# A change to a kernel

A Trainium2 kernel in Tile for eight cores. Each change is traced through the code before it is run; then its result is given, and at the end why.

## The inputs

From the reference program:

~~~python
D_MODEL = 1024
BATCH = 1
SEQ = 512
DEPTH = 1
CHUNK = 64
MEM_LEN = 256
NORM_EPS = 1e-6
GN_EPS = 1e-5
LRU_W = 512
LRU_BLOCKS = 8
LRU_BW = LRU_W // LRU_BLOCKS
CONV_W = 4
LRU_C = 8.0
CA_HEADS = 8
CA_HD = 64
CA_PREV = 8
CA_BAND = (CA_PREV + 1) * CHUNK
REL_CLIP = 128
RET_HEADS = 8
RET_HD = 64
RET_VD = 64
DIFF_HEADS = 4
DIFF_HD = 64
DIFF_VD = 2 * DIFF_HD
Q_BLOCK = 128
MX_HEADS = 4
MX_HD = 128
N_GROUPS = 4
EXP_PER_GROUP = 8
N_EXPERTS = N_GROUPS * EXP_PER_GROUP
TOP_K = 2
D_EXPERT = 512
MOE_BLOCK = 256
N_BRANCH = 4
BRANCH_W = 512
SPLIT_WIDTHS = (
    LRU_W, LRU_W,
    CA_HEADS * CA_HD, CA_HEADS * CA_HD, CA_HEADS * CA_HD,
    RET_HEADS * RET_HD, RET_HEADS * RET_HD, RET_HEADS * RET_VD, RET_HEADS * RET_VD,
    DIFF_HEADS * 2 * DIFF_HD, DIFF_HEADS * 2 * DIFF_HD, DIFF_HEADS * DIFF_VD,
    N_BRANCH * D_MODEL,
)
IN_COLS = sum(SPLIT_WIDTHS)
kernel_name = "hybrid_lru_chunkattn_retention_diffattn_hmoe"
~~~

The reference program's inputs, by name, type and shape, before any split over the cores:

~~~text
x: bfloat16 [1, 512, 1024]
mem: bfloat16 [1, 256, 1024]
norm_mix: bfloat16 [1, 1024]
w_in: bfloat16 [1, 1024, 10240]
conv_w: bfloat16 [1, 4, 512]
conv_b: bfloat16 [1, 512]
lru_wa: bfloat16 [1, 8, 64, 64]
lru_ba: bfloat16 [1, 512]
lru_wx: bfloat16 [1, 8, 64, 64]
lru_bx: bfloat16 [1, 512]
lru_lambda: bfloat16 [1, 512]
ca_rel_bias: bfloat16 [1, 8, 257]
diff_lambda: bfloat16 [1, 4, 64]
diff_subln: bfloat16 [1, 128]
w_branch: bfloat16 [1, 4, 512, 1024]
w_out: bfloat16 [1, 1024, 1024]
norm_mem: bfloat16 [1, 1024]
mem_norm: bfloat16 [1024]
w_mq: bfloat16 [1, 1024, 512]
w_mk: bfloat16 [1, 1024, 512]
w_mv: bfloat16 [1, 1024, 512]
w_mo: bfloat16 [1, 512, 1024]
norm_ffn: bfloat16 [1, 1024]
w_group: bfloat16 [1, 1024, 4]
b_group: bfloat16 [1, 4]
w_router: bfloat16 [1, 1024, 32]
b_router: bfloat16 [1, 32]
w1: bfloat16 [1, 32, 1024, 512]
w3: bfloat16 [1, 32, 1024, 512]
w2: bfloat16 [1, 32, 512, 1024]
final_norm: bfloat16 [1024]
~~~

## The kernel

This version passes the check below. Parts that the changes do not touch are left out, as marked.

~~~python
import numpy as np
import ml_dtypes
import concourse.bass as bass
from concourse import mybir
BF = mybir.dt.bfloat16
FH = mybir.dt.float16
F32 = mybir.dt.float32
U32 = mybir.dt.uint32
ALU = mybir.AluOpType
ACT = mybir.ActivationFunctionType
AX = mybir.AxisListType
ALLC = ("core_a", "core_b", "hbm")
GROUPS = [list(range(8))]
NEG = -1.0e30
CAP = 72
LOW = min(CAP, 64)
PAIR = 128
NXB = -(-(512 - LOW) // LOW)
def input_shard_spec():
    return {
        "conv_w": (None, None, ALLC),
        "conv_b": (None, ALLC),
# ... lines 23 to 52 left out
def kernel(tc, ins, outs):
    nc = tc.nc
    cb_d, pc_d = _consts(nc)
    V, S, G, PE = nc.vector, nc.scalar, nc.gpsimd, nc.tensor
    mm = PE.matmul
    def stt(out, in0, scalar, in1, op0, op1, **kw):
        return V.scalar_tensor_tensor(out, in0, scalar, in1, op0, op1, **kw)
    with tc.sbuf_pool(name="base", bufs=1) as base, \
         tc.sbuf_pool(name="arena", bufs=1) as ar, \
         tc.psum_pool(name="ps", bufs=6) as pp:
        def ps(shape, dt=F32):
            return pp.tile(shape, dt, tag="ps", bufs=6, name="ps")
        def warm(n):
            pw = ps([128, 512])
            for _ in range(n):
                mm(pw[:], wz[:, 0:128], wz[:])
        def T(shape, dt, name):
            return base.tile(shape, dt, name=name)
        KB = 1024
        class Region:
            def __init__(self, start, size):
                self.start, self.end, self.cur = start, start + size, start
            def __call__(self, shape, dt, name, bufs=1, tag=None):
                n = int(np.prod(shape[1:])) * mybir.dt.size(dt)
                n = (n + 31) // 32 * 32
                o = self.cur
                self.cur += n * bufs
                assert self.cur <= self.end, (name, self.cur, self.end)
                return ar.tile(shape, dt, name=name, tag=tag or name, bufs=bufs, offset=o)
        RB = Region(0, 64 * KB)
# ... lines 83 to 90 left out
        def load_up(reg, e, a=None):
            a = a or reg([128, 8, 1024], BF, f"w13_{e}")
            c = reg([128, 4, 1024], BF, f"w2_{e}")
            nc.sync.dma_start(out=a[:, :, 0:512], in_=ins["w1"][0, e].rearrange("(k p) n -> p k n", p=128))
            nc.sync.dma_start(out=a[:, :, 512:1024], in_=ins["w3"][0, e].rearrange("(k p) n -> p k n", p=128))
            ew[e] = (a, c)
        def load_down(e, k0=0, k1=4):
            nc.sync.dma_start(out=ew[e][1][:, k0:k1], in_=ins["w2"][0, e, 128 * k0:128 * k1].rearrange("(k p) n -> p k n", p=128))
        def load_expert(reg, e, a=None):
            load_up(reg, e, a)
            load_down(e)
# ... lines 102 to 113 left out
        dlam = T([128, 4, 64], BF, "dlam")
        mh = T([128, 8], F32, "mh")
        nlam = T([128, 1], F32, "nlam")
        xmy = T([64, 1024], BF, "xmy")
# ... lines 118 to 123 left out
        thr = T([128, 16], F32, "thr")
        it32 = T([128, 96], F32, "it32")
        ith = T([128, 4, CAP], FH, "ith")
        sy = T([128, 8, 3, 64], FH, "sy")
# ... lines 128 to 132 left out
        G_MEM, G_FFN, G_FIN = 0, 8, 16
        CB, CS = 64 * KB, 100 * KB
        if True:
            RX = Region(CB, 16 * KB)
            R1 = Region(CB + 16 * KB, CS - 16 * KB)
            RL = Region(CB, 16 * KB)
            Q = R1
            ET = mybir.EngineType
# ... lines 141 to 161 left out
            V.memset(wz[:], 0.0)
            V.memset(mh[:], -0.5)
            V.memset(onesf[:], 1.0)
            V.memset(junk[:], 1.0)
# ... lines 166 to 193 left out
            frd = nc.dram_tensor("frow_d", [640], BF)
            off = dict(ax=0, ag=512, bq=1024, bk=1536, bv=2048, cq=2560, ck=3072, cv=3584, cg=4096, dq=4608, dk=5120, dv=5632, g=6144)
            def wsl(start, n):
                return ins["w_in"][0, :, bass.ds(start, n)].rearrange("(k p) n -> p k n", p=128)
# ... lines 198 to 204 left out
            def load2(wt, lo, hi):
                nc.sync.dma_start(out=wt[:, :, 0:64], in_=wsl(pid * 64 + off[lo], 64))
                nc.sync.dma_start(out=wt[:, :, 64:128], in_=wsl(pid * 64 + off[hi], 64))
# ... lines 208 to 216 left out
            def rstd_pow(out, ssum, n, eps):
                t = base.tile(list(ssum.shape), F32, tag="rsm", bufs=4, name="rsm")
                V.tensor_scalar(t[:], ssum, 1.0 / n, eps, ALU.mult, ALU.add)
                G.tensor_tensor(out, t[:], mh[0:ssum.shape[0], 0:ssum.shape[1]], ALU.pow)
            xn = RX([128, 4, 1024], FH, "xn")
            ssx = Q([128, 4], F32, "ssx")
            rx = Q([128, 4], F32, "rx")
            for t in range(4):
                if t % 2 == 1:
                    S.activation(xn[:, t], xin[:, t], ACT.Square, accum_out=ssx[:, t:t + 1])
                else:
                    stt(xn[:, t], xin[:, t], 1.0, xin[:, t], ALU.mult, ALU.mult, accum_out=ssx[:, t:t + 1])
            V.tensor_copy(identh[:], ident)
            V.tensor_scalar(id2[:], ident, 2.0, None, ALU.mult)
# ... lines 231 to 281 left out
            def proj(wt):
                p = ps([128, 512])
                for k in range(8):
                    mm(p[:], wt[:, k], hT[:, k], start=(k == 0), stop=(k == 7))
                return p
# ... lines 287 to 289 left out
            def s8(ap):
                return ap.rearrange("p (s c) -> p s c", s=8)
# ... lines 292 to 297 left out
            def params():
                pt = ps([128, 48], BF)
                PE.transpose(pt[:], prow[:], ident[0:48, 0:48])
                V.tensor_copy(prm[:], pt[:])
                V.tensor_scalar(lr[hi64, 6:8], prm[hi64, 30:32], 0.5, None, ALU.mult)
                for j in range(4):
                    V.tensor_scalar(dcw[:, j], ident, prm[:, 25 + j:26 + j], None, ALU.mult)
                V.tensor_scalar(sub8[:], prm[:, 24:25], 0.8, None, ALU.mult)
            nsp = lr[hi64, 5:6]
            sp_ = Q([128, 8], F32, "sp_")
            def lc(i):
                return sp_[hi64, i:i + 1]
            def f_sp0():
                stt(lc(0), lamc[hi64], -1.0, lamc[hi64], ALU.mult, ALU.min)
                S.activation(lc(1), lc(0), ACT.Exp)
                V.tensor_scalar(lr[hi64, 3:4], lamc[hi64], -1.0, 0.0, ALU.mult, ALU.max)
            def f_sp1():
                V.tensor_scalar(lc(2), lc(1), 2.0, None, ALU.add)
                V.reciprocal(lc(3), lc(2))
                stt(lc(4), lc(1), 2.0, lc(3), ALU.mult, ALU.mult)
                S.activation(lc(5), lc(4), ACT.Exp)
                V.tensor_scalar(lc(6), lc(1), 1.0, None, ALU.add)
            def f_sp2():
                V.tensor_tensor(lc(2), lc(6), lc(5), ALU.add)
                V.tensor_tensor(lc(0), lc(6), lc(5), ALU.subtract)
                V.reciprocal(lc(3), lc(2))
                V.tensor_tensor(lc(0), lc(0), lc(3), ALU.mult)
                stt(lc(4), lc(0), 2.0, lc(4), ALU.mult, ALU.add)
            def f_sp3():
                V.tensor_tensor(lr[hi64, 4:5], lc(4), lr[hi64, 3:4], ALU.add)
                V.tensor_scalar(nsp, lr[hi64, 4:5], -4.0, None, ALU.mult)
            def f_p1():
                p = proj(w1t)
                S.copy(xr[hi64, 3:515], p[hi64])
                V.tensor_copy(cq[0:64], p[0:64])
            cgt = Q([128, 4, 64], F32, "cgt")
            cgs = Q([128, 4, 64], F32, "cgs")
            def f_v(t):
                p = ps([128, 320])
                for k in range(8):
                    mm(p[:], hT[:, k, 128 * t:128 * t + 128], wvt[:, k], start=(k == 0), stop=(k == 7))
                if t % 2 == 0:
                    S.copy(vv[:, t], p[:, 0:256])
                else:
                    V.tensor_copy(vv[:, t], p[:, 0:256])
                S.activation(cgt[:, t], p[:, 256:320], ACT.Tanh, scale=0.5)
                stt(cgs[:, t], cgt[:, t], 1.0, p[:, 256:320], ALU.add, ALU.mult)
            def f_conv():
                p = ps([128, 512])
                for j in range(4):
                    mm(p[:], dcw[:, j], xr[:, j:j + 512], start=(j == 0), stop=(j == 3))
                S.activation(xc[hi64], p[hi64], ACT.Identity, bias=prm[hi64, 29:30])
# ... lines 350 to 354 left out
            def f_lru1():
                pr, pi = ps([128, 512]), ps([128, 512])
                mm(pr[:], wlr[:, 0], xc[:])
                mm(pi[:], wlr[:, 1], xc[:])
                S.activation(tr[hi64], pr[hi64], ACT.Tanh, bias=lr[hi64, 6:7], scale=0.5)
                S.activation(ti[hi64], pi[hi64], ACT.Tanh, bias=lr[hi64, 7:8], scale=0.5)
            def f_lru2():
                S.activation(av[hi64], tr[hi64], ACT.Exp, bias=nsp, scale=nsp)
                S.activation(tt_[hi64], tr[hi64], ACT.Tanh, bias=nsp, scale=nsp)
                S.activation(tr[hi64], av[hi64], ACT.Square)
                stt(cv[hi64], ti[hi64], 1.0, xc[hi64], ALU.add, ALU.mult)
            def f_lru3():
                stt(tt_[hi64], tr[hi64], 1.0, tt_[hi64], ALU.add, ALU.mult)
            def f_lru4():
                S.activation(tr[hi64], tt_[hi64], ACT.Sqrt, scale=-0.25)
            def f_lru5():
                V.tensor_tensor(cv2[hi64], cv[hi64], tr[hi64], ALU.mult)
            def f_lru6():
                V.tensor_tensor_scan(hs[hi64], av[hi64], cv2[hi64], 0.0, ALU.mult, ALU.add)
            def f_lru7():
                stt(sy[hi64, :, 0, :], s8(hs[hi64]), 0.5, s8(g1[hi64]), ALU.mult, ALU.mult)
            def f_p2():
                p = proj(w2t)
                V.tensor_copy(xg[hi64], p[hi64])
                S.mul(ck[0:64], p[0:64], 0.125)
                G.tensor_tensor(g1[hi64], xg[hi64], xg[hi64], ALU.mult)
                G.tensor_scalar(g2[hi64], g1[hi64], 0.044715, 1.0, ALU.mult, ALU.add)
                G.tensor_tensor(g1[hi64], g2[hi64], xg[hi64], ALU.mult)
            def f_gelu():
                S.activation(g2[hi64], g1[hi64], ACT.Tanh, scale=0.7978845608028654)
            def f_gelu2():
                stt(g1[hi64], g2[hi64], 1.0, xg[hi64], ALU.add, ALU.mult)
            def f_gate_mm(j):
                p = ps([128, 512])
                for k in range(8):
                    mm(p[:], wgt[:, k, 128 * j:128 * j + 128], hT[:, k], start=(k == 0), stop=(k == 7))
                return p
            def f_gate_act(j, p):
                S.activation(sg[:, :, j, :], s8(p[:]), ACT.Tanh, scale=0.5)
            def f_gate(j):
                f_gate_act(j, f_gate_mm(j))
# ... lines 396 to 401 left out
            def A1(n):
                w, i = tiles[n]
                nk = 128 * (i + 1)
                if i == 3:
                    pos[w] = pp.tile([128, 512], F32, tag="ac", bufs=2, name="ac")
                qt, bl, br = (bq, jrev, brev[:]) if w == 0 else (dq, islope[:], abase)
                sp = ps([128, 512])
                mm(sp[:, 0:nk], qt[:, 128 * i:128 * i + 128], bdk[:, 0:nk], start=True, stop=False)
                mm(sp[:, 0:nk], bl, br[:, 512 - nk:512], start=False, stop=True)
                V.tensor_reduce(sts[n][:, 0:1], sp[:, 0:nk], axis=AX.X, op=ALU.max, negate=True)
                S.activation(pes[n % 3][:, 0:nk], sp[:, 0:nk], ACT.Exp, bias=sts[n][:, 0:1], accum_out=sts[n][:, 1:2])
            def A2(n):
                nk = 128 * (tiles[n][1] + 1)
                V.reciprocal(sts[n][:, 2:3], sts[n][:, 1:2])
                V.tensor_scalar(pns[n % 3][:, 0:nk], pes[n % 3][:, 0:nk], sts[n][:, 2:3], None, ALU.mult)
            def B(n):
                w, i = tiles[n]
                nk = 128 * (i + 1)
                ptp = ps([128, 512], FH)
                for kb in range(i + 1):
                    PE.transpose(ptp[:, 128 * kb:128 * kb + 128], pns[n % 3][:, 128 * kb:128 * kb + 128], identh[:])
                if n in (0, 4, 5, 6):
                    S.copy(pTs[n % 3][:, 0:nk], ptp[:, 0:nk])
                else:
                    V.tensor_copy(pTs[n % 3][:, 0:nk], ptp[:, 0:nk])
            def C(n):
                w, i = tiles[n]
                for kb in range(i + 1):
                    lv = vv[:, kb, 0:128] if w == 0 else vv[:, kb, 128:256]
                    mm(pos[w][:, 128 * i:128 * i + 128], lv, pTs[n % 3][:, 128 * kb:128 * kb + 128], start=(kb == 0), stop=(kb == i))
                if i == 0:
                    if w == 0:
                        S.copy(sy[0:64, :, 0, :], s8(pos[w][0:64]))
                    else:
                        S.copy(sy[:, :, 2, :], s8(pos[w][:]))
# ... lines 437 to 440 left out
            def f_ret1(kb):
                nq = 512 - 128 * kb
                sp = ps([128, 512])
                mm(sp[:, 0:nq], ck[:, 128 * kb:128 * kb + 128], cq[:, 128 * kb:512])
                V.tensor_tensor(sd[:, kb, 0:nq], sp[:, 0:nq], dtab[:, 0:nq], ALU.mult)
            def f_ret2():
# ... lines 447 to 458 left out
                V.tensor_scalar(rct[:], ba[:, :, 1], 1e-5, None, ALU.add)
                G.tensor_tensor(rc[:], rct[:], mh[:, 0:4], ALU.pow)
                return po, ba, rc
            def f_ret2b(po, ba, rc):
                nmr = Q([128, 4], F32, "nmr")
                stt(nmr[:], ba[:, :, 0], -1.0, rc[:], ALU.mult, ALU.mult)
                for i in range(4):
                    V.tensor_scalar(on0[:, i], po[:, i], rc[:, i:i + 1], nmr[:, i:i + 1], ALU.mult, ALU.add)
            def f_ret2c():
                for d in range(2):
                    stt(on[:, :, d], on0[:], 0.5, cgs[:], ALU.mult, ALU.mult)
            def f_ret3():
                ptp = ps([128, 512], FH)
                for i in range(4):
                    PE.transpose(ptp[:, 128 * i:128 * i + 128], on[:, i].rearrange("p a b -> p (a b)"), identh[:])
                V.tensor_copy(sy[:, :, 1, :], s8(ptp[:]))
# ... lines 475 to 478 left out
            def f_mem1():
                S.activation(mT[:].rearrange("p a b -> p (a b)"), memt[:], ACT.Square, accum_out=msm[:, 0:1])
                rstd_pow(msm[:, 1:2], msm[:, 0:1], 1024.0, 1e-6)
                V.tensor_copy(mmf[:], mmem[:])
            def f_mem2a():
                V.tensor_scalar(memn, memt[:], msm[:, 1:2], None, ALU.mult)
            def f_mem2b():
                for kh in range(2):
                    pt = ps([128, 4, 128], FH)
                    for k4 in range(4):
                        PE.transpose(pt[:, k4], memn.rearrange("p (c k) -> p k c", k=8)[:, 4 * kh + k4], identh[:])
                    V.tensor_tensor(mT[:, 4 * kh:4 * kh + 4], pt[:], mmf[:, 4 * kh:4 * kh + 4].unsqueeze(2).to_broadcast([128, 4, 128]), ALU.mult)
            def f_mem3():
                pk = ps([128, 2, 128])
                for k in range(8):
                    mm(pk[:, 0], wmk[:, k], mT[:, k], start=(k == 0), stop=(k == 7))
                for k in range(8):
                    mm(pk[:, 1], mT[:, k], wmv[:, k], start=(k == 0), stop=(k == 7))
                S.copy(skv[:].rearrange("p (a b) -> p a b", a=2), pk[:])
            def f_x():
                pt = ps([128, 8, 64], BF)
                for k in range(8):
                    PE.transpose(pt[:, k], xmy[:, 128 * k:128 * k + 128], ident[0:64, 0:64])
                S.copy(xT[:], pt[:])
            dl = Q([128, 8], F32, "dl")
            dlt = Q([128, 64], F32, "dlt")
            def f_dlam1():
                for i in range(2):
                    stt(dlt[:], dlam[:, 2 * i], 1.0, dlam[:, 2 * i + 1], ALU.mult, ALU.mult, accum_out=dl[:, i:i + 1])
                S.activation(dl[:, 2:4], dl[:, 0:2], ACT.Exp)
            def f_dlam2():
                V.tensor_sub(dl[:, 4:5], dl[:, 3:4], dl[:, 2:3])
                V.tensor_scalar(nlam[:], dl[:, 4:5], 0.2, None, ALU.subtract)
# ... lines 512 to 533 left out
        with tc.collective(replica_groups=GROUPS, shared_outs=[ry[:], rg[:], rkv[:]], sems=3) as cc:
# ... lines 535 to 541 left out
            G.iota(thr[:], pattern=[[LOW, 16]], base=0, channel_multiplier=0, allow_small_or_imprecise_dtypes=True)
            G.iota(it32[:], pattern=[[1, 96]], base=0, channel_multiplier=0, allow_small_or_imprecise_dtypes=True)
            for e in range(4):
                V.tensor_scalar(ith[:, e], it32[:, 0:CAP], -1.0 if e % 2 else 1.0, float(CAP) if e % 2 else 1.0, ALU.mult, ALU.add)
            wmqh = wmq[:].bitcast(FH)
            cc.remote_dma_broadcast_einops(rkv[:], skv[:], remote_sem=s1, repeat="R p c -> S p R c")
# ... lines 548 to 552 left out
            RE = Region(CB, 16 * KB)
            E2 = Region(CB + 40 * KB, 24 * KB)
            R2 = Region(CB + 64 * KB, 27 * KB)
            Q = RE
            load_up(Region(CB + 16 * KB, 24 * KB), 1)
            E3 = Region(0, 24 * KB)
            def fl(t):
                return t[:].rearrange("p a b -> p (a b)")
            def gk(b):
                return rg[:, 2 * b:2 * b + 2].rearrange("p r j c -> p (r j c)")
            ryv = ry[:].rearrange("p (h m) j c -> p h m j c", m=2)
            od = Q([128, 4, 64], F32, "od")
            stt(od[:], ryv[:, :, 1, 2, :], nlam[:], ryv[:, :, 0, 2, :], ALU.mult, ALU.add)
            osq = Q([128, 4, 64], BF, "osq")
            V.tensor_tensor(osq[:], od[:], od[:], ALU.mult)
# ... lines 568 to 573 left out
            pss = pp.tile([64, 4], F32, tag="ac", bufs=2, name="ac")
            def ab(d):
                ds_ = slice(128 * d, 128 * d + 128)
                for r in range(8):
                    mm(pb[:, d], wab[0:64, r, ds_], ry[0:64, r, 0, :], start=(r == 0), stop=(r == 7))
                    mm(pa[:, d], wab[hi64, r, ds_], ry[hi64, r, 0, :], start=(r == 0), stop=(r == 7))
            for d in range(4):
                ab(d)
            for h in range(4):
                mm(pss[:, h:h + 1], osq[:, h], ones[:, 0:1])
            sv = Q([64, 4], F32, "sv")
            rstd_pow(sv[:], pss[:], 128.0, 1e-5)
            for d in range(4, 8):
                ab(d)
            rd = Q([64, 4, 64], F32, "rd")
            V.tensor_tensor(rd[:], ident[0:64, 0:64].unsqueeze(1).to_broadcast([64, 4, 64]), sv[:].unsqueeze(2).to_broadcast([64, 4, 64]), ALU.mult)
            cc.wait_inc(s1, 16, acquire=[rkv[:]])
            cc.wait_inc(s2, 16, acquire=[rg[:]])
            ms.__exit__(None, None, None)
        if True:
            m = [Q([128, 512], F32, f"m{i}") for i in range(4)]
            stt(m[0][:], gk(0), 1.0, fl(pa), ALU.add, ALU.mult)
            stt(m[1][:], gk(1), 1.0, fl(pb), ALU.add, ALU.mult)
            G.tensor_tensor(m[0][:], m[1][:], m[0][:], ALU.add)
            def cproj(d):
                for j in range(4):
                    mm(pc_[:, d], wc[:, j, 128 * d:128 * d + 128], yc[:, j], start=(j == 0), stop=(j == 3))
            for d in range(4):
                cproj(d)
            prd = pp.tile([128, 256], F32, tag="ac", bufs=2, name="ac")
            mm(prd[:], onesf[:], fl(rd))
            for d in range(4, 8):
                cproj(d)
            yd = Q([128, 4, 64], FH, "yd")
            stt(fl(yd), fl(od), sub8[:], prd[:], ALU.mult, ALU.mult)
            pds = [ps([128, 4, 64]) for _ in range(2)]
            for d in range(8):
                for j in range(4):
                    mm(pds[d // 4][:, d % 4], wd[:, j, 128 * d:128 * d + 128], yd[:, j], start=(j == 0), stop=(j == 3))
            po = [pp.tile([128, 4, 64], F32, tag="ac", bufs=2, name="ac") for _ in range(2)]
            warm(4)
            stt(m[2][:], gk(2), 1.0, fl(pc_), ALU.add, ALU.mult)
            mg = Q([128, 8, 64], FH, "mg")
            for hh in range(2):
                c = slice(256 * hh, 256 * hh + 256)
                if hh == 0:
                    V.tensor_add(m[2][:], m[2][:], m[0][:])
                stt(m[3][:, c], gk(3)[:, c], 1.0, fl(pds[hh]), ALU.add, ALU.mult)
                V.tensor_add(fl(mg)[:, c], m[3][:, c], m[2][:, c])
            x1h = Q([128, 8, 64], FH, "x1h")
            Q = R2
            x1 = Q([128, 8, 64], F32, "x1")
            x1l = Q([128, 8, 64], FH, "x1l")
            sq1 = Q([128, 8, 64], BF, "sq1")
            for d in range(8):
                pz = po[d // 4][:, d % 4]
                mm(pz, id2[:], xT[:, d], start=True, stop=False)
                for k in range(8):
                    mm(pz, wout[:, k, 128 * d:128 * d + 128], mg[:, k], start=False, stop=(k == 7))
            S.mul(x1h[:, 0:4], po[0][:], 0.5)
            V.tensor_scalar(x1h[:, 4:8], po[1][:], 0.5, None, ALU.mult)
            S.activation(sq1[:, 0:4], x1h[:, 0:4], ACT.Square)
            S.activation(sq1[:, 4:8], x1h[:, 4:8], ACT.Square)
            V.tensor_scalar(x1[:, 4:8], po[1][:], 0.5, None, ALU.mult)
            V.tensor_scalar(x1[:, 0:4], po[0][:], 0.5, None, ALU.mult)
            V.tensor_tensor(x1l[:], x1[:], x1h[:], ALU.subtract)
            def gain(col):
                return prm[:, col:col + 8].unsqueeze(2).to_broadcast([128, 8, 64])
            def norm_sums(sq):
                pn_ = ps([128, 1])
                for hh in range(2):
                    for d in range(8):
                        mm(pn_[64 * hh:64 * hh + 64, :], sq[:, d], ones[:, 0:1], start=(d == 0), stop=(d == 7))
                return pn_
            pq = ps([128, 4, 64])
            for h in range(4):
                for k in range(8):
                    mm(pq[:, h], wmqh[:, k, 128 * h:128 * h + 128], x1h[:, k], start=(k == 0), stop=(k == 7))
            qm = Q([128, 4, 64], FH, "qm")
            S.mul(qm[:], pq[:], float(128 ** -0.5))
            pn1 = norm_sums(sq1)
            r1 = Q([128, 1], F32, "n1r")
            rstd_pow(r1[:], pn1[:], 1024.0, 1e-6)
            psc = ps([128, 2, 256])
            for h in range(4):
                mm(psc[64 * (h // 2):64 * (h // 2) + 64, h % 2], qm[:, h], rkv[:, 2 * h:2 * h + 2, 0:128])
            sm = Q([128, 8], F32, "sm")
            for hh in range(2):
                V.tensor_reduce(sm[:, hh:hh + 1], psc[:, hh], axis=AX.X, op=ALU.max, negate=True)
                V.tensor_scalar(sm[:, 2 + hh:3 + hh], sm[:, hh:hh + 1], r1[:], None, ALU.mult)
            px = [pp.tile([128, 4, 64], F32, tag="ac", bufs=2, name="ac") for _ in range(2)]
            warm(9)
            pm = Q([128, 2, 256], FH, "pm")
            pmn = Q([128, 2, 256], FH, "pmn")
            for hh in range(2):
                S.activation(pm[:, hh], psc[:, hh], ACT.Exp, bias=sm[:, 2 + hh:3 + hh], scale=r1[:], accum_out=sm[:, 4 + hh:5 + hh])
            ptm = ps([128, 4, 128], FH)
            pmT = Q([128, 4, 128], FH, "pmT")
            for hh in range(2):
                V.reciprocal(sm[:, 6 + hh:7 + hh], sm[:, 4 + hh:5 + hh])
                V.tensor_scalar(pmn[:, hh], pm[:, hh], sm[:, 6 + hh:7 + hh], None, ALU.mult)
                for mb in range(2):
                    PE.transpose(ptm[:, 2 * hh + mb], pmn[:, hh, 128 * mb:128 * mb + 128], identh[:])
            warm(2)
            S.copy(pmT[:, 0:2], ptm[:, 0:2])
            V.tensor_copy(pmT[:, 2:4], ptm[:, 2:4])
            pom = ps([128, 4, 64])
            for h in (0, 2, 1, 3):
                for mb in range(2):
                    mm(pom[:, h], rkv[:, 2 * h + mb, 128:256], pmT[:, 2 * (h % 2) + mb, 64 * (h // 2):64 * (h // 2) + 64], start=(mb == 0), stop=(mb == 1))
            om = Q([128, 4, 64], FH, "om")
            S.copy(om[:], pom[:])
            x2 = Q([128, 8, 64], F32, "x2")
            xh = Q([128, 8, 64], FH, "xh")
            xl = Q([128, 8, 64], FH, "xl")
            xg2 = Q([128, 8, 64], F32, "xg2")
            sq2 = Q([128, 8, 64], BF, "sq2")
            for d in range(8):
                pz = px[d // 4][:, d % 4]
                mm(pz, identh[:], x1h[:, d], start=True, stop=False)
                mm(pz, identh[:], x1l[:, d], start=False, stop=False)
                for k in range(4):
                    mm(pz, wmo[:, k, 128 * d:128 * d + 128], om[:, k], start=False, stop=(k == 3))
            def gainh(col, hh):
                return prm[:, col + 4 * hh:col + 4 * hh + 4].unsqueeze(2).to_broadcast([128, 4, 64])
            a4, b4 = slice(0, 4), slice(4, 8)
            for hh, h4 in enumerate((a4, b4)):
                S.copy(x2[:, h4], px[hh][:])
                S.activation(sq2[:, h4], x2[:, h4], ACT.Square)
            V.tensor_tensor(xh[:, a4], x2[:, a4], gainh(G_FFN, 0), ALU.mult)
            V.tensor_tensor(xg2[:, a4], x2[:, a4], gainh(G_FFN, 0), ALU.mult)
            V.tensor_tensor(xh[:, b4], x2[:, b4], gainh(G_FFN, 1), ALU.mult)
            G.tensor_tensor(xg2[:, b4], x2[:, b4], gainh(G_FFN, 1), ALU.mult)
            V.tensor_tensor(xl[:, a4], xg2[:, a4], xh[:, a4], ALU.subtract)
            pn2 = norm_sums(sq2)
            ptt = ps([128, 4, 128], FH)
            for d in range(8):
                PE.transpose(ptt[64 * (d // 4):64 * (d // 4) + 64, d % 4], xh[:, d], identh[:])
            r2 = Q([128, 1], F32, "n2r")
            rstd_pow(r2[:], pn2[:], 1024.0, 1e-6)
            V.tensor_tensor(xl[:, 4:8], xg2[:, 4:8], xh[:, 4:8], ALU.subtract)
            tSs = [Q([128, 256], FH, f"tS{i}") for i in range(2)]
            for i in range(2):
                S.activation(tSs[i][:], ptt[:].rearrange("p a b -> p (a b)")[:, 256 * i:256 * i + 256], ACT.Copy, scale=r2[:])
            S.copy(ew[1][1][0:1, 0, 0:1], tSs[1][0:1, 0:1])
            nc.sync.dma_start(out=ew[1][1][:, 0, 0:512], in_=ins["w2"][0, 1, 0:128, 0:512])
            plg = ps([128, 36])
            for hh in range(2):
                for d in range(8):
                    mm(plg[64 * hh:64 * hh + 64], xh[:, d], wrt[:, d], start=(d == 0), stop=False)
                for d in range(8):
                    mm(plg[64 * hh:64 * hh + 64], xl[:, d], wrt[:, d], start=False, stop=(d == 7))
            rTs = [Q([128, 8, 256], FH, f"rT{i}") for i in range(2)]
            def rTd(rows, r, d):
                return rTs[d // 2][rows, r, 128 * (d % 2):128 * (d % 2) + 128]
            rW = Q([128, 8, 4], F32, "rW")
            rM = Q([128, 8, 4], BF, "rM")
            stt(lg[:, 0:4], plg[:, 0:4], r2[:], brt[:, 0:4], ALU.mult, ALU.add)
            stt(lg[:, 8:40], plg[:, 4:36], r2[:], brt[:, 4:36], ALU.mult, ALU.add)
            gm = Q([128, 8], F32, "gm")
            gi = Q([128, 8], U32, "gi")
            V.max(gm[:], lg[:, 0:8])
            V.max_index(gi[:], gm[:], lg[:, 0:8])
            ng = Q([128, 4], F32, "ng")
            V.tensor_scalar(ng[:, 0:1], gm[:, 0:1], -1.0, None, ALU.mult)
            ge = Q([128, 4], F32, "ge")
            S.activation(ge[:], lg[:, 0:4], ACT.Exp, bias=ng[:, 0:1], accum_out=ng[:, 1:2])
            gif = Q([128, 1], F32, "gif")
            V.tensor_copy(gif[:], gi[:, 0:1])
            ngm = Q([128, 4], F32, "ngm")
            V.tensor_scalar(ngm[:], it32[:, 0:4], gif[:], NEG, ALU.not_equal, ALU.mult)
            el = Q([128, 4, 8], F32, "el")
            V.tensor_tensor(el[:], lg[:, 8:40].rearrange("p (g e) -> p g e", g=4), ngm[:].unsqueeze(2).to_broadcast([128, 4, 8]), ALU.add)
            em = Q([128, 8], F32, "em")
            ei = Q([128, 8], U32, "ei")
            elf = el[:].rearrange("p g e -> p (g e)")
            V.max(em[:], elf)
            V.max_index(ei[:], em[:], elf)
            wv = Q([128, 6], F32, "wv")
            V.tensor_sub(wv[:, 0:1], em[:, 1:2], em[:, 0:1])
            S.activation(wv[:, 1:2], wv[:, 0:1], ACT.Exp)
            S.activation(junk[:, 0:1], junk[:, 1:2], ACT.Silu)
            eif = Q([128, 2], F32, "eif")
            V.tensor_copy(eif[:], ei[:, 0:2])
            sM = Q([128, 32], BF, "sM")
            sM1 = Q([128, 32], F32, "sM1")
            V.tensor_scalar(sM1[:], it32[:, 0:32], eif[:, 0:1], None, ALU.is_equal)
            stt(sM[:], it32[:, 0:32], eif[:, 1:2], sM1[:], ALU.is_equal, ALU.add)
            V.tensor_copy(ew[1][1][0:1, 0, 512:513], sM[0:1, 0:1])
            nc.sync.dma_start(out=ew[1][1][:, 0, 512:1024], in_=ins["w2"][0, 1, 0:128, 512:1024])
            load_down(1, 1, 4)
            load_up(E2, 2)
            load_up(E3, 3)
            load_down(2)
            for n in (0, 2, 1, 3):
                c = slice(256 * n, 256 * n + 256)
                nc.sync.dma_start(out=ew[3][1][:, :, c], in_=ins["w2"][0, 3, :, c].rearrange("(k p) n -> p k n", p=128))
            stt(wv[:, 2:3], wv[:, 1:2], 1.0, ng[:, 1:2], ALU.add, ALU.mult)
            V.reciprocal(wv[:, 3:4], wv[:, 2:3])
            V.tensor_tensor(wv[:, 4:5], wv[:, 3:4], wv[:, 1:2], ALU.mult)
            sW = Q([128, 32], F32, "sW")
            sW1 = Q([128, 32], F32, "sW1")
            V.tensor_scalar(sW1[:], it32[:, 0:32], eif[:, 0:1], wv[:, 3:4], ALU.is_equal, ALU.mult)
            V.tensor_scalar(sW[:], it32[:, 0:32], eif[:, 1:2], wv[:, 4:5], ALU.is_equal, ALU.mult)
            V.tensor_add(sW[:], sW[:], sW1[:])
            warm(10)
            with tc.collective(replica_groups=GROUPS, shared_outs=[rTs[0][:], rTs[1][:], rM[:], rW[:]], sems=4) as cc:
                s1, s2, s3, s4 = cc.sems
                cc.remote_dma_broadcast_einops(rTs[0][:], tSs[0][:], remote_sem=s1, repeat="R p f -> S p R f")
                cc.remote_dma_broadcast_einops(rM[:], sM[:].rearrange("p (s g) -> p s g", s=8), remote_sem=s2, rearrange="R p S g -> S p R g")
                cc.remote_dma_broadcast_einops(rTs[1][:], tSs[1][:], remote_sem=s4, repeat="R p f -> S p R f")
                cc.remote_dma_broadcast_einops(rW[:], sW[:].rearrange("p (s g) -> p s g", s=8), remote_sem=s3, rearrange="R p S g -> S p R g")
                cc.wait_inc(s2, 16, acquire=[rM[:]])
                cc.wait_inc(s1, 16, acquire=[rTs[0][:]])
                cc.wait_inc(s4, 16, acquire=[rTs[1][:]])
                cc.wait_inc(s3, 16, acquire=[rW[:]])
            Q = Region(24 * KB, 32 * KB)
            R3 = Region(CB + 16 * KB, 24 * KB)
            R4 = Region(CB + 40 * KB, 24 * KB)
            ovf = Region(56 * KB, 8 * KB)([128, 8, 8, 64], FH, "ovf")
            msk = rM
            pcnt = ps([128, 4])
            for r in range(8):
                mm(pcnt[:], blk, msk[:, r], start=(r == 0), stop=(r == 7))
            ppos = ps([128, 8, 4])
            mm(ppos[:], tri, msk[:], start=True, stop=False)
            for r in range(7):
                mm(ppos[:, r + 1:8], blk, msk[:, r].unsqueeze(1).to_broadcast([128, 7 - r, 4]), start=False, stop=(r == 6))
            slot = Q([128, 8, 4], FH, "slot")
            smn = Q([128, 8, 4], FH, "smn")
            cnt = Q([128, 2, 2], F32, "cnt")
            lim = Q([128, 2, 2], F32, "lim")
            oh = Q([128, 8, 4, CAP], FH, "oh")
            xe = Q([128, 8, 4 * CAP], FH, "xe")
            def onehot(o, it, sl, r, rows=slice(0, 128)):
                V.tensor_tensor(o[rows, r], it[rows], sl[rows, r].unsqueeze(2).to_broadcast([rows.stop - rows.start, 4, CAP]), ALU.is_equal)
            psum2 = Q([128, 2], F32, "psum2")
            pq_ = pcnt[:].rearrange("p (a b) -> p a b", a=2)
            V.tensor_copy(cnt[:], pq_)
            V.tensor_tensor(psum2[:], cnt[:, :, 0], cnt[:, :, 1], ALU.add)
            stt(slot[:], ppos[:], 1.0, msk[:], ALU.add, ALU.mult)
            V.tensor_scalar(psum2[:], psum2[:], float(PAIR), float(LOW - CAP), ALU.is_gt, ALU.mult)
            onehot(oh, ith, slot, 0)
            s4 = smn[:].rearrange("p r (a b) -> p r a b", a=2)
            for b in range(2):
                stt(s4[:, :, :, b], slot[:].rearrange("p r (a b) -> p r a b", a=2)[:, :, :, b], float(-CAP),
                    psum2[:].unsqueeze(1).to_broadcast([128, 8, 2]), ALU.add, ALU.is_le)
            V.tensor_tensor(smn[:], smn[:], slot[:], ALU.mult)
            warm(5)
            acc = [ps([128, 4 * CAP]) for _ in range(6)] + [pp.tile([128, 4 * CAP], F32, tag="ac", bufs=2, name="ac") for _ in range(2)]
            def gmm(d, r):
                mm(acc[2 * d][:], rTd(slice(0, 64), r, d), oh[0:64, r].rearrange("p e c -> p (e c)"), start=(r == 0), stop=(r == 7))
                mm(acc[2 * d + 1][:], rTd(hi64, r, d), oh[hi64, r].rearrange("p e c -> p (e c)"), start=(r == 0), stop=(r == 7))
            for r in range(8):
                if r > 0:
                    onehot(oh, ith, smn, r)
                for d in (3, 0, 1):
                    gmm(d, r)
            cex = Q([128, 4], F32, "cex")
            cmx = Q([128, 1], F32, "cmx")
            cge = Q([128, 16], F32, "cge")
            nxf = Q([128, 1], F32, "nxf")
            nxi = Q([128, 1], mybir.dt.int32, "nxi")
            rWh = Q([128, 8, 4], FH, "rWh")
            V.tensor_scalar(lim[:], psum2[:].unsqueeze(2).to_broadcast([128, 2, 2]), float(CAP), None, ALU.add)
            limv = lim[:].rearrange("p a b -> p (a b)")
            V.tensor_tensor(cex[:], cnt[:].rearrange("p a b -> p (a b)"), limv, ALU.subtract)
            V.tensor_reduce(cmx[:], cex[:], axis=AX.X, op=ALU.max)
            V.tensor_scalar(cge[:, 0:NXB], thr[:, 0:NXB], cmx[:], None, ALU.is_lt)
            V.reduce_sum(nxf[:], cge[:, 0:NXB], axis=AX.X)
            V.tensor_copy(nxi[:], nxf[:])
            for d in (3, 0, 1):
                S.copy(xe[:, d], acc[2 * d][:])
                V.tensor_copy(xe[:, 4 + d], acc[2 * d + 1][:])
            for r in range(8):
                gmm(2, r)
            S.copy(xe[:, 2], acc[4][:])
            V.tensor_copy(xe[:, 6], acc[5][:])
            V.tensor_copy(rWh[:], rW[:])
            nx = nc.values_load(nxi[0:1, 0:1], min_val=0, max_val=NXB)
            ot = Q([128, 2, 512], FH, "ot")
            ye = Q([128, 2, 1024], FH, "ye")
            sls = Q([128, 8, CAP], F32, "sls")
            hds = [Q([128, 4, 128], FH, f"hd{i}") for i in range(4)]
            ohw = Q([64, 8, 2, 128], FH, "ohw")
            oht = Q([64, 8, 2, CAP], FH, "oht")
            for e in range(4):
                pad = slice(0, 128 - CAP) if e % 2 else slice(CAP, 128)
                S.copy(hds[e][:, :, pad], wz[:, 0:4 * (128 - CAP)].rearrange("p (f c) -> p f c", f=4))
            yreg = Region(CB + 69 * KB, 4 * KB)
            x2h = Region(CB + 68 * KB, KB)([128, 8, 64], FH, "x2h")
            S.copy(x2h[:], x2[:])
            def hslot(e):
                return hds[e][:, :, 128 - CAP:128] if e % 2 else hds[e][:, :, 0:CAP]
            def f_ohw(o):
                ov_ = o[0:64].rearrange("p r (q z) c -> p r q z c", z=2)
                wv_ = rWh[0:64].rearrange("p r (q z) -> p r q z", z=2)
                def wb_(z):
                    return wv_[:, :, :, z].unsqueeze(3).to_broadcast([64, 8, 2, CAP])
                G.memset(ohw[:, :, :, CAP:128], 0.0)
                G.tensor_tensor(ohw[:, :, :, 0:CAP], ov_[:, :, :, 0], wb_(0), ALU.mult)
                G.tensor_tensor(oht[:], ov_[:, :, :, 1], wb_(1), ALU.mult)
                od_ = ohw[:, :, :, 128 - CAP:128]
                G.tensor_tensor(od_, od_, oht[:], ALU.add)
            def f_ot(q):
                pt = ps([128, 512], FH)
                for r in range(8):
                    PE.transpose(pt[:, 64 * r:64 * r + 64], ohw[:, r, q], identh[0:64, 0:64])
                S.copy(ot[:, q], pt[:])
            def f_hu(e, xe):
                w13 = ew[e][0]
                ph_, pu = ps([128, 4, CAP]), ps([128, 4, CAP])
                cs = slice(e * CAP, e * CAP + CAP)
                for z, pz in ((0, ph_), (512, pu)):
                    for f in range(4):
                        for k in (3, 7, 0, 4, 1, 5, 2, 6):
                            mm(pz[:, f], w13[:, k, z + 128 * f:z + 128 * f + 128], xe[:, k, cs], start=(k == 3), stop=(k == 6))
                sl = sls[:, 4 * (e % 2):4 * (e % 2) + 4]
                S.activation(sl, ph_[:], ACT.Silu)
                V.tensor_tensor(hslot(e), sl, pu[:], ALU.mult)
            yTs = [yreg([128, 8, 128], FH, f"yT{i}") for i in range(2)]
            groups = (0, 4, 2, 6)
            def f_y(q, g):
                d0 = groups[g]
                p = pp.tile([128, 2, 128], F32, tag="ac", bufs=2, name="ac")
                for i in range(2):
                    ds_ = slice(128 * (d0 + i), 128 * (d0 + i) + 128)
                    for e in (2 * q, 2 * q + 1):
                        cs = slice(128 - CAP, 128) if e % 2 else slice(0, CAP)
                        for f in range(4):
                            c = slice(0, 128) if e % 2 == 0 and f == 0 else cs
                            mm(p[:, i, c], ew[e][1][:, f, ds_], hds[e][:, f, c], start=(e % 2 == 0 and f == 0), stop=(e % 2 == 1 and f == 3))
                if g % 2 == 0:
                    S.copy(yTs[q][:, d0:d0 + 2], p[:])
                else:
                    V.tensor_copy(yTs[q][:, d0:d0 + 2], p[:])
            def f_yt(q, g, spare=False):
                d0 = groups[g]
                pt = pp.tile([128, 256], FH, tag="ac", bufs=2, name="ac") if spare else ps([128, 256], FH)
                for i in range(2):
                    PE.transpose(pt[:, 128 * i:128 * i + 128], yTs[q][:, d0 + i], identh[:])
                o = ye[:, q, 128 * d0:128 * d0 + 256]
                if g % 2 == 0:
                    V.tensor_copy(o, pt[:])
                else:
                    S.copy(o, pt[:])
            def f_c(q, d, p):
                mm(p[:], ye[:, q, 128 * d:128 * d + 128], ot[:, q], start=(q == 0), stop=(q == 1))
            def f_experts(oh, xe, emit):
                f_ohw(oh)
                f_hu(0, xe)
                f_hu(1, xe)
                f_hu(2, xe)
                for g in range(4):
                    f_y(0, g)
                f_ot(0)
                f_ot(1)
                for g in range(4):
                    f_yt(0, g)
                f_hu(3, xe)
                pcs = {}
                order = (0, 1, 4, 5, 2, 3, 6, 7)
                def first(d):
                    pcs[d] = pp.tile([128, 512], F32, tag="ac", bufs=2, name="ac") if d == 7 else ps([128, 512])
                    f_c(0, d, pcs[d])
                def second(d):
                    f_c(1, d, pcs[d])
                    out(d)
                def out(d):
                    i = order.index(d)
                    emit(i // 4, i % 4, d, pcs[d][:].rearrange("p (s c) -> p s c", s=8))
                first(0); first(1); first(4)
                f_y(1, 0); f_y(1, 1); f_yt(1, 0)
                f_y(1, 2); f_yt(1, 1)
                f_y(1, 3); f_yt(1, 2)
                second(0); f_c(1, 1, pcs[1]); f_yt(1, 3, spare=True); out(1); second(4)
                for d in (5, 2, 3, 6, 7):
                    first(d); second(d)
                pw = pp.tile([128, 512], F32, tag="ac", bufs=2, name="ac")
                for _ in range(3):
                    mm(pw[:], wz[:, 0:128], wz[:])
            def sched():
                return tc.manual_schedule(engines={ET.SP, ET.Activation, ET.DVE, ET.PE})
            RV = Region(CB, 16 * KB)
            oh2 = RV([128, 8, 4, CAP], FH, "oh2")
            xe2 = RV([128, 8, 4 * CAP], FH, "xe2")
            itx = RV([128, 4, CAP], FH, "itx")
            szs = [RV([128, 8, 4, 64], FH, "sz0"), Region(CB + 64 * KB, 4 * KB)([128, 8, 4, 64], FH, "sz1")]
            mo.__exit__(None, None, None)
            with tc.If(nx > 0, preferred_fallthrough_block=False) as cond:
                for d in range(8):
                    S.copy(ovf[:, d].rearrange("p s c -> p (s c)"), wz[:])
                V.tensor_scalar(itx[:], ith[:], float(LOW), 1000.0, ALU.is_gt, ALU.mult)
                V.tensor_tensor(itx[:], itx[:], ith[:], ALU.add)
                V.tensor_tensor(slot[:], slot[:], limv.unsqueeze(1).to_broadcast([128, 8, 4]), ALU.subtract)
                with tc.For_i(0, nx, 1):
                    for r in range(8):
                        onehot(oh2, itx, slot, r)
                    V.tensor_scalar(slot[:], slot[:], float(LOW), None, ALU.subtract)
                    for d in range(4):
                        a0, a1 = ps([128, 4 * CAP]), ps([128, 4 * CAP])
                        for r in range(8):
                            mm(a0[:], rTd(slice(0, 64), r, d), oh2[0:64, r].rearrange("p e c -> p (e c)"), start=(r == 0), stop=(r == 7))
                            mm(a1[:], rTd(hi64, r, d), oh2[hi64, r].rearrange("p e c -> p (e c)"), start=(r == 0), stop=(r == 7))
                        S.copy(xe2[:, d], a0[:])
                        V.tensor_copy(xe2[:, 4 + d], a1[:])
                    f_experts(oh2, xe2, lambda q, i, d, pv: V.tensor_tensor(ovf[:, d], pv, ovf[:, d], ALU.add))
                with sched():
                    f_experts(oh, xe, lambda q, i, d, pv: V.tensor_tensor(szs[q][:, :, i, :], pv, ovf[:, d], ALU.add))
            with cond.Else():
                def emit(q, i, d, pv):
                    if i % 2 == 0:
                        V.tensor_copy(szs[q][:, :, i, :], pv)
                    else:
                        S.copy(szs[q][:, :, i, :], pv)
                with sched():
                    f_experts(oh, xe, emit)
            mo = sched()
            mo.__enter__()
            rzs = [R3([128, 8, 4, 64], FH, f"rz{i}") for i in range(2)]
            sq3s = [R3([128, 4, 64], BF, f"sq3{i}") for i in range(2)]
            xfs = [R3([128, 4, 64], FH, f"xf{i}") for i in range(2)]
            fSs = [R3([128, 256], FH, f"fS{i}") for i in range(2)]
            r3 = R3([128, 1], F32, "n3r")
            rFs = [R4([128, 8, 256], FH, f"rF{i}") for i in range(2)]
            rR = R4([128, 8, 1], F32, "rR")
            oF = R4([128, 8, 512], BF, "oF")
            def hqj(ap, q):
                return ap.rearrange("p (h q j) c -> p h q j c", h=2, q=2)[:, :, q]
            with tc.collective(replica_groups=GROUPS, shared_outs=[rzs[0][:], rzs[1][:], rFs[0][:], rFs[1][:], rR[:]], sems=5) as cc:
                for q in range(2):
                    cc.remote_dma_broadcast_einops(rzs[q][:], szs[q][:], remote_sem=cc.sems[q], rearrange="R p S d c -> S p R d c")
                pxs = []
                for q in range(2):
                    p = ps([128, 256])
                    mm(p[:], identh[:], hqj(x2h[:], q), start=True, stop=False)
                    pxs.append(p)
                ptfs = [ps([128, 2, 128], FH) for _ in range(2)]
                pn3 = ps([128, 1])
                def f_sum(q, rs):
                    for r in rs:
                        mm(pxs[q][:], identh[:], rzs[q][:, r].rearrange("p d c -> p (d c)"), start=False, stop=(r == 7))
                def f_xf(q):
                    p = pxs[q]
                    V.tensor_tensor(xfs[q][:].rearrange("p (h j) c -> p h j c", h=2), p[:].rearrange("p (h j c) -> p h j c", h=2, j=2),
                                    prm[:, G_FIN:G_FIN + 8].rearrange("p (h q j) -> p h q j", h=2, q=2)[:, :, q].unsqueeze(3).to_broadcast([128, 2, 2, 64]), ALU.mult)
                    S.activation(sq3s[q][:].rearrange("p a b -> p (a b)"), p[:], ACT.Square)
                def f_fin(q):
                    for j in range(2):
                        for h in range(2):
                            PE.transpose(ptfs[q][64 * h:64 * h + 64, j], xfs[q][:, 2 * h + j], identh[:])
                    V.tensor_copy(fSs[q][:], ptfs[q][:].rearrange("p a b -> p (a b)"))
                    cc.remote_dma_broadcast_einops(rFs[q][:], fSs[q][:], remote_sem=cc.sems[2 + q], repeat="R p f -> S p R f")
                cc.wait_inc(cc.sems[0], 16, acquire=[rzs[0][:]])
                cc.wait_inc(cc.sems[1], 16, acquire=[rzs[1][:]])
                f_sum(0, range(8))
                f_xf(0)
                f_sum(1, range(4))
                f_fin(0)
                f_sum(1, range(4, 8))
                f_xf(1)
                f_fin(1)
                for hh in range(2):
                    for q in range(2):
                        for i in range(4):
                            mm(pn3[64 * hh:64 * hh + 64, :], sq3s[q][:, i], ones[:, 0:1], start=(q == 0 and i == 0), stop=(q == 1 and i == 3))
                rstd_pow(r3[:], pn3[:], 1024.0, 1e-6)
                cc.remote_dma_broadcast_einops(rR[:], r3[:], remote_sem=cc.sems[4], repeat="R p f -> S p R f")
                cc.wait_inc(cc.sems[2], 16, acquire=[rFs[0][:]])
                cc.wait_inc(cc.sems[3], 16, acquire=[rFs[1][:]])
                cc.wait_inc(cc.sems[4], 16, acquire=[rR[:]])
            ov = outs[0][0].rearrange("(r p) (h f) -> h p r f", p=64, h=2)
            k = 0
            for r0, r1 in ((0, 2), (2, 5), (5, 8)):
                for r in range(r0, r1):
                    for q in range(2):
                        o = oF[:, r, 256 * q:256 * q + 256]
                        if k % 3 == 2:
                            S.activation(o, rFs[q][:, r], ACT.Copy, scale=rR[:, r])
                        else:
                            V.tensor_scalar(o, rFs[q][:, r], rR[:, r], None, ALU.mult)
                        k += 1
                for h in range(2):
                    nc.sync.dma_start(out=ov[h, :, r0:r1], in_=oF[64 * h:64 * h + 64, r0:r1])
        mo.__exit__(None, None, None)
~~~

## The check

Each version is built for the chip and then run in the instruction-level simulator with its race detector on. The run must end, and the outputs must be finite and agree with the reference within bounds. A version can fail by a data race, a semaphore race, a deadlock, NaN or inf, wrong values, a read of memory that it has not written, or a refusal by the build. The simulator fills memory that was never written with NaN and refuses most reads of bytes that still belong to an earlier tile. Tile gives a tile its slot at its first write; tiles of one tag take their slots in the order in which the code first writes them, while other ready work may be reordered; a deadlock over slots is found when the kernel is built.

## Change 1, to the kernel above

~~~diff
--- before.py
+++ after.py
@@ -768,20 +768,20 @@
             for n in (0, 2, 1, 3):
                 c = slice(256 * n, 256 * n + 256)
                 nc.sync.dma_start(out=ew[3][1][:, :, c], in_=ins["w2"][0, 3, :, c].rearrange("(k p) n -> p k n", p=128))
-            stt(wv[:, 2:3], wv[:, 1:2], 1.0, ng[:, 1:2], ALU.add, ALU.mult)
-            V.reciprocal(wv[:, 3:4], wv[:, 2:3])
-            V.tensor_tensor(wv[:, 4:5], wv[:, 3:4], wv[:, 1:2], ALU.mult)
             sW = Q([128, 32], F32, "sW")
             sW1 = Q([128, 32], F32, "sW1")
-            V.tensor_scalar(sW1[:], it32[:, 0:32], eif[:, 0:1], wv[:, 3:4], ALU.is_equal, ALU.mult)
-            V.tensor_scalar(sW[:], it32[:, 0:32], eif[:, 1:2], wv[:, 4:5], ALU.is_equal, ALU.mult)
-            V.tensor_add(sW[:], sW[:], sW1[:])
             warm(10)
             with tc.collective(replica_groups=GROUPS, shared_outs=[rTs[0][:], rTs[1][:], rM[:], rW[:]], sems=4) as cc:
                 s1, s2, s3, s4 = cc.sems
                 cc.remote_dma_broadcast_einops(rTs[0][:], tSs[0][:], remote_sem=s1, repeat="R p f -> S p R f")
                 cc.remote_dma_broadcast_einops(rM[:], sM[:].rearrange("p (s g) -> p s g", s=8), remote_sem=s2, rearrange="R p S g -> S p R g")
                 cc.remote_dma_broadcast_einops(rTs[1][:], tSs[1][:], remote_sem=s4, repeat="R p f -> S p R f")
+                G.tensor_scalar(wv[:, 2:3], wv[:, 1:2], 1.0, ng[:, 1:2], ALU.add, ALU.mult)
+                G.tensor_scalar(wv[:, 3:4], wv[:, 2:3], -1.0, None, ALU.pow)
+                G.tensor_tensor(wv[:, 4:5], wv[:, 3:4], wv[:, 1:2], ALU.mult)
+                G.tensor_scalar(sW1[:], it32[:, 0:32], eif[:, 0:1], wv[:, 3:4], ALU.is_equal, ALU.mult)
+                G.tensor_scalar(sW[:], it32[:, 0:32], eif[:, 1:2], wv[:, 4:5], ALU.is_equal, ALU.mult)
+                G.tensor_tensor(sW[:], sW[:], sW1[:], ALU.add)
                 cc.remote_dma_broadcast_einops(rW[:], sW[:].rearrange("p (s g) -> p s g", s=8), remote_sem=s3, rearrange="R p S g -> S p R g")
                 cc.wait_inc(s2, 16, acquire=[rM[:]])
                 cc.wait_inc(s1, 16, acquire=[rTs[0][:]])
@@ -827,7 +827,7 @@
             for r in range(8):
                 if r > 0:
                     onehot(oh, ith, smn, r)
-                for d in (3, 0, 1):
+                for d in (0, 1, 3):
                     gmm(d, r)
             cex = Q([128, 4], F32, "cex")
             cmx = Q([128, 1], F32, "cmx")
@@ -842,7 +842,7 @@
             V.tensor_scalar(cge[:, 0:NXB], thr[:, 0:NXB], cmx[:], None, ALU.is_lt)
             V.reduce_sum(nxf[:], cge[:, 0:NXB], axis=AX.X)
             V.tensor_copy(nxi[:], nxf[:])
-            for d in (3, 0, 1):
+            for d in (0, 1, 3):
                 S.copy(xe[:, d], acc[2 * d][:])
                 V.tensor_copy(xe[:, 4 + d], acc[2 * d + 1][:])
             for r in range(8):
@@ -886,8 +886,8 @@
                 cs = slice(e * CAP, e * CAP + CAP)
                 for z, pz in ((0, ph_), (512, pu)):
                     for f in range(4):
-                        for k in (3, 7, 0, 4, 1, 5, 2, 6):
-                            mm(pz[:, f], w13[:, k, z + 128 * f:z + 128 * f + 128], xe[:, k, cs], start=(k == 3), stop=(k == 6))
+                        for k in (0, 4, 1, 5, 3, 7, 2, 6):
+                            mm(pz[:, f], w13[:, k, z + 128 * f:z + 128 * f + 128], xe[:, k, cs], start=(k == 0), stop=(k == 6))
                 sl = sls[:, 4 * (e % 2):4 * (e % 2) + 4]
                 S.activation(sl, ph_[:], ACT.Silu)
                 V.tensor_tensor(hslot(e), sl, pu[:], ALU.mult)
~~~

### Trace

1. The hunks, in order.
 - Hunk 1a removes six DVE instructions: the `stt` into `wv[:, 2:3]`, the reciprocal into `wv[:, 3:4]`, the product into `wv[:, 4:5]`, and three writes of `sW1` and `sW`. The tiles `sW` and `sW1` are still created after `warm`'s preceding DMA lines.
 - Hunk 1b adds six Pool instructions inside the second collective, after the sends of `rTs[0]`, `rM` and `rTs[1]` and before the send of `sW`. Buffers: `wv`, `ng`, `it32`, `eif`, `sW1`, `sW`.
 - Hunk 2 changes the `gmm` order from (3, 0, 1) to (0, 1, 3). PSUM tiles `acc[0..3]` (tag `ps`) and `acc[6..7]` (tag `ac`).
 - Hunk 3 makes the copies into `xe` follow the same new order.
 - Hunk 4 changes the k order in `f_hu` to (0, 4, 1, 5, 3, 7, 2, 6), with start at k == 0 and stop at k == 6.

2. Arithmetic of hunk 1. The first new line computes `(wv1 + 1.0) * ng1`, as the removed `stt` did with `in1` holding one column; here `ng[:, 1:2]` is a [128, 1] pointer scalar. The second computes `x ** -1`. Here wv1 = exp(second − first) lies in (0, 1], and ng1 is the sum of four exponentials whose largest is exp(0) = 1, so x lies above 1 and at most 8. No zero or negative base reaches the power. `wv[:, 4:5]` is again the first weight times wv1. The two one-hot lines compare with `eif` columns and scale by columns 3 and 4; the add joins them. The resulting `sW` has the same meaning, apart from rounding.

3. Legality on Pool. Are all operands in SBUF? `wv`, `ng`, `eif`, `sW` and `sW1` come from `Q`, which is `R2` in the arena; `it32` is from `base`. None is PSUM, which the Trainium skill says GpSimd cannot touch. Every dtype is F32, so the two pointer scalars agree. `G.tensor_scalar` already appears in `f_p2`, and `ALU.pow` on Pool in `rstd_pow`, there as a tensor_tensor. Whether Pool's tensor_scalar accepts `pow` or `is_equal` the Trainium skill does not say; no printed line forbids either. A residual doubt stays on this point.

4. Who writes the inputs before the first Pool read? `wv[:, 1:2]` comes from `S.activation(wv[:, 1:2], wv[:, 0:1], ACT.Exp)`; `ng[:, 1:2]` from the accumulator output of the `ge` activation; `eif` from `V.tensor_copy(eif[:], ei[:, 0:2])`; `it32` from a Pool iota in the first collective. All stand earlier in code and under these names. The accesses are tile accesses, so the cross-engine waits are generated from their dependencies. No hand-placed wait went with the removed DVE lines.

5. The chain on Pool itself: column 2, column 3, column 4, then `sW1`, `sW`, and the in-place add. Could one Pool instruction read another's unfinished output? Each partition is read and written on the same rows, so by the Trainium skill's GPSIMD reference the owning Q7 core is the same one for both; Tile in addition tracks the read-after-write. Pointer scalars are on the same partition too.

6. The send of `sW` after the add: could the DMA read bytes before the Pool write lands? The source `sW[:]` is a tracked tile operand, and the send stands after the add. The third collective has the same shape: `rstd_pow` ends in a Pool write of `r3`, followed by `cc.remote_dma_broadcast_einops(rR[:], r3[:], ...)` within the block. The dependency on the completion of the add orders it.

7. Can moving work inside the collective hang it? The six instructions depend on ACT, DVE and earlier Pool results only; none depends on `wait_inc(s1..s4)`. All four waits still follow all four sends, each semaphore keeps one send and the value 16. A core that is late with `sW` delays s3 on its peers, and peers already hold its three other sends. No cycle appears.

8. Arena addresses. `sW` and `sW1` keep their place in the sequence of `Q` calls: the removed lines allocated nothing. Could a later tile overwrite `sW` before the send reads it? Later regions near it: `sz1` covers offsets 0 to 4 KiB of R2, `x2h` 4 to 5 KiB and `yTs` 5 to 9 KiB. The R2 tiles sum to x1 2048 + x1l 1024 + sq1 1024 + qm 512 + r1 32 + sm 32 + pm, pmn, pmT 3072 + om 512 = 8256 bytes, then x2 to 10304, and xh onward. `sW` is beyond 9 KiB, so untouched by them.

9. Hunk 2, slots. Tag `ps` first writes run: r = 0, d = 0 gives `acc[0]`, `acc[1]`; d = 1 gives `acc[2]`, `acc[3]`; the later `gmm(2, r)` loop gives `acc[4]`, `acc[5]`. Tag `ac`: d = 3 gives `acc[6]`, `acc[7]`. Order inside each tag matches the creation order, as before; only the interleaving of the two tags changed.

10. Does `acc[0]` now wait for a slot that needs PE to go on? Preceding `ps` tiles include `plg`, two `pw`, `pcnt` and `ppos`. `plg` is read by the `lg` lines, `pcnt` by `V.tensor_copy(cnt[:], pq_)`, `ppos` by the `slot` line; all precede `onehot(oh, ith, slot, 0)`, which the first `gmm` needs anyway. The `pw` tiles end with PE's own earlier matmuls. The `ac` slots were freed by the `px` copies into `x2`. No release depends on a later matmul.

11. Accumulation in `gmm`: for each accumulator, r = 0 starts, a middle r = 4 adds, r = 7 stops. Eight separate banks hold eight accumulators, so interleaving d does not clear another's bits. `oh[:, r]` is written before each trip.

12. Hunk 3: `xe` rows 0, 1, 3 and 4, 5, 7 come from `acc[0..3]`, `acc[6]`, `acc[7]`; rows 2 and 6 follow from `acc[4]`, `acc[5]`. All eight rows are written before `f_hu`.

13. Hunk 4: the tuple holds each of 0 to 7 once; first is 0 with start, last is 6 with stop. For f = 0, a middle f and f = 3, each group finishes before the next starts in the 1152-byte bank tile, and the Trainium skill's PSUM page says a start clears bits, not data. Earlier columns survive. `xe2` is complete before its call as well.

14. Weighing. No certain fault was found. The riskiest new access is the Pool write of `sW` just ahead of its broadcast, closed by the tracked dependency into `cc.remote_dma_broadcast_einops(rW[:], sW[:]...)`. The lesser doubt is a build refusal of `pow` or `is_equal` in Pool's tensor_scalar, without support in the printed lines. The forecast is a pass.

Verdict before the run: it passes the check (chance of passing: 86 in 100).

### Result

The version was refused by the build.

~~~text
AssertionError: tensor_scalar on nc.gpsimd: op0=pow and op1=bypass must each be one of bypass, add, subtract, mult, max, min, is_equal, is_gt, is_ge, is_le, is_lt, the Pool engine's TENSOR_SCALAR op set (neuron-cc: NCC_IXCG966 "Instruction engine check failed (Pool)"; a bit-vector op pair is a Vector-engine-only form there, NCC_IBIR766). not_equal and the bit-vector ops run on nc.vector.tensor_scalar; divide, pow, mod and abs_max on neither engine's tensor_scalar
~~~

## Trying a fix

The message refuses a Pool tensor_scalar with op0=pow and op1=bypass. Only `G.tensor_scalar(wv[:, 3:4], wv[:, 2:3], -1.0, None, ALU.pow)`, added by the change, has that form; step 3 left it as a doubt. The other three new Pool tensor_scalar lines use add, mult and is_equal, all in the printed set, as are the mult and add in `f_p2`. A repair can supply 1/x in `wv[:, 3:4]` on Pool at the same place. `rstd_pow` already runs `ALU.pow` as a Pool tensor_tensor against `mh`, which holds -0.5. That power squared is 1/x, and column 5 of the six-column `wv` is unused, so no tile is added.

~~~diff
--- before.py
+++ after.py
@@ -778,5 +778,6 @@
                 cc.remote_dma_broadcast_einops(rTs[1][:], tSs[1][:], remote_sem=s4, repeat="R p f -> S p R f")
                 G.tensor_scalar(wv[:, 2:3], wv[:, 1:2], 1.0, ng[:, 1:2], ALU.add, ALU.mult)
-                G.tensor_scalar(wv[:, 3:4], wv[:, 2:3], -1.0, None, ALU.pow)
+                G.tensor_tensor(wv[:, 5:6], wv[:, 2:3], mh[:, 0:1], ALU.pow)
+                G.tensor_tensor(wv[:, 3:4], wv[:, 5:6], wv[:, 5:6], ALU.mult)
                 G.tensor_tensor(wv[:, 4:5], wv[:, 3:4], wv[:, 1:2], ALU.mult)
                 G.tensor_scalar(sW1[:], it32[:, 0:32], eif[:, 0:1], wv[:, 3:4], ALU.is_equal, ALU.mult)
~~~

Both new lines are Pool tensor_tensor forms, with `pow` and `mult` already used that way in the kernel. The base lies between 1 and 8, so the root and its square stay finite and differ from the reciprocal only by rounding. `mh` is written early and `wv` keeps its size. The remaining risk is a second fault hidden behind the build refusal, in the Pool pointer scalars or the reordered matmuls; the code shows none. Chance of passing: 90 in 100.

The patched version passed the check.

The run confirms that the build takes the two Pool `tensor_tensor` lines and that the version passes the check; it was not run on a chip. The patch cures the fault: the refused instruction is gone and the six steps stay on Pool, at the cost of a seventh. No other printed Pool `tensor_scalar` uses pow. The run took all hunks together, so the new matmul orders are not proven alone.

## Why change 1 failed

The deciding rule comes from the build's message: the op set belongs to the instruction together with its engine, so an op that Pool takes in `tensor_tensor` may be refused in its `tensor_scalar`. For `pow` the message goes further: neither Pool nor the Vector engine takes it in `tensor_scalar`, so moving the refused line to `V.tensor_scalar` would not help. Operand dtype, memory and ordering play no part. Before the change these lines were safe because `V.reciprocal(wv[:, 3:4], wv[:, 2:3])` made the inverse on DVE and needed no power.

On a chip. The build refuses this version, so no program exists and nothing reaches a chip.

The trace in hindsight. Step 3 went wrong. It met the right instruction and noted `ALU.pow` "on Pool in `rstd_pow`, there as a tensor_tensor", then kept the difference only as a residual doubt because "no printed line forbids either". That gives the lack of a prohibition too much weight as permission. Step 14 repeated it as a "lesser doubt" and forecast a pass.

The printed code held a strong sign. Every printed Pool power in the passing kernel is a `tensor_tensor` against `mh`, a [128, 8] tile filled with one constant, -0.5. The line `V.tensor_scalar(rct[:], ba[:, :, 1], 1e-5, None, ALU.add)` even leaves its second op unused, and the next line takes the power in a separate `G.tensor_tensor`. A constant tile is an odd expense if a scalar power were accepted. This points to the limit, while the exact op list stands only in the message. Step 3's doubt over `is_equal` was unfounded: it is in the list, and the patched version passes with both `is_equal` lines on Pool.

To carry over. When a change adds a `tensor_scalar` or moves one to another engine, check each of its ops against that engine's op set for the instruction; the same ALU op used in a Pool `tensor_tensor`, as pow is here, does not show that `tensor_scalar` takes it.
